# A change to a kernel

A Trainium2 kernel in Tile. Each change is traced through the code before it is run; then its result is given, and at the end why.

## The inputs

From the reference program:

~~~python
D_MODEL = 1024
BATCH = 1
SEQ = 2048
DEPTH = 1
HEAD_DIM = 64
FOX_HEADS = 8
DIFF_HEADS = 4
FOX_WIDTH = FOX_HEADS * HEAD_DIM
DIFF_WIDTH = DIFF_HEADS * 2 * HEAD_DIM
MIX_WIDTH = FOX_WIDTH + DIFF_WIDTH
IN_WIDTH = 3 * FOX_WIDTH + FOX_HEADS + 3 * DIFF_WIDTH
D_FF = ((8 * D_MODEL // 3 + 255) // 256) * 256
BLOCK_Q = 128
EPS = 1e-6
kernel_name = "fox_diffattn_hybrid_adaln"
_drawn_inputs = setup_inputs
def setup_inputs(seed: int = 0) -> dict:
    key = jax.random.key(seed)
    ks = jax.random.split(key, 20)
    f32 = jnp.float32
    nrm = lambda k, shape, s: jax.random.normal(k, shape, f32) * s
    d = D_MODEL
    return {
        "x": nrm(ks[0], (BATCH, SEQ, d), 1.0),
        "c": nrm(ks[1], (BATCH, d), 1.0),
        "ln1_g": 1.0 + nrm(ks[2], (DEPTH, d), 0.02),
        "ln2_g": 1.0 + nrm(ks[3], (DEPTH, d), 0.02),
        "w_ada": nrm(ks[4], (DEPTH, d, 6 * d), 0.5 * d ** -0.5),
        "b_ada": nrm(ks[5], (DEPTH, 6 * d), 0.02),
        "w_in": nrm(ks[6], (DEPTH, d, IN_WIDTH), d ** -0.5),
        "b_f": 1.5 + nrm(ks[7], (DEPTH, FOX_HEADS), 0.1),
        "fox_qk_g": 1.0 + nrm(ks[8], (DEPTH, 2, HEAD_DIM), 0.02),
        "diff_qk_g": 1.0 + nrm(ks[9], (DEPTH, 2, HEAD_DIM), 0.02),
        "diff_lam": nrm(ks[10], (DEPTH, 4, HEAD_DIM), 0.1),
        "diff_norm_g": 1.0 + nrm(ks[11], (DEPTH, 2 * HEAD_DIM), 0.02),
        "w_out": nrm(ks[12], (DEPTH, MIX_WIDTH, d), MIX_WIDTH ** -0.5),
        "w_gate": nrm(ks[13], (DEPTH, d, D_FF), d ** -0.5),
        "w_up": nrm(ks[14], (DEPTH, d, D_FF), d ** -0.5),
        "w_down": nrm(ks[15], (DEPTH, D_FF, d), D_FF ** -0.5),
    }
def setup_inputs(seed=0):
    import zlib
    import numpy as np
    out = dict(_drawn_inputs(seed))
    spreads = {}
    factors = {'ln1_g': 8.0,
     'ln2_g': 8.0,
     'b_f': 8.0,
     'fox_qk_g': 8.0,
     'diff_qk_g': 8.0,
     'diff_lam': 3.723,
     'diff_norm_g': 26.131}
    for name, (base, spread) in spreads.items():
        noise = np.random.default_rng([zlib.crc32(name.encode()), seed]).standard_normal(out[name].shape)
        drawn = base * np.exp(spread * noise) if base else spread * noise
        out[name] = __import__('jax').numpy.asarray(drawn.astype(out[name].dtype))
    for name, factor in factors.items():
        out[name] = (out[name] * factor).astype(out[name].dtype)
    return out
~~~

## The kernel

This version passes the check below. Parts that the changes do not touch are left out, as marked.

~~~python
import math
import concourse.bass as bass
import concourse.tile as tile
from concourse import mybir
from concourse.bass_isa import ReduceOp
from concourse.masks import make_identity
from concourse._compat import with_exitstack
F32 = mybir.dt.float32
F16 = mybir.dt.float16
BF16 = mybir.dt.bfloat16
I32 = mybir.dt.int32
AF = mybir.ActivationFunctionType
ALU = mybir.AluOpType
AX = mybir.AxisListType
P = 128
S = 2048
D = 1024
NB = S // P
KT = D // P
HD = 64
DFF = 2816
NFF = DFF // P
CH = 2
NCHUNK = NFF // CH
QC = 512
NQ = S // QC
EPS = 1e-6
OUTSPLIT = (3, 6, 11)
OTAGS = ("ip", "mx")
PVLAG = 3
MXLEAD = 4
TAIL = 20
INBEG = 25
UPG = 80
SHARE = 0.8
FIRST = 2
EARLY = (5,)
FTAGS = ("mx", "st")
PTAGS = ("ip", "pv", "pv")
XFIRST = (0,)
QORDER = (0, 1, 2, 3)
HILO = ("AG",)
GUARD = 2.0**-17
EXPMASK = 0x7F800000
PSHIFT = 5.0 * math.log(2.0)
NEG = -1.0e30
LAM0 = 0.8 - 0.6 * math.exp(-0.3 * 0)
AUGC = (2.0**10, 2.0**-1, 2.0**-12)
GROUPS = [("diff", i) for i in range(4)] + [("fox", i) for i in range(4)]
@with_exitstack
def trunk(ctx, tc, t):
    nc = tc.nc
    const = ctx.enter_context(tc.tile_pool(name="const", bufs=1))
    big = ctx.enter_context(tc.tile_pool(name="big", bufs=1))
    tiny = ctx.enter_context(tc.tile_pool(name="tiny", bufs=1))
    ps = ctx.enter_context(tc.tile_pool(name="ps", bufs=1, space=bass.MemoryType.PSUM))
    dram = ctx.enter_context(tc.tile_pool(name="dram", bufs=1, space=bass.MemoryType.DRAM))
    V, A, G, T = nc.vector, nc.scalar, nc.gpsimd, nc.tensor
    PSB = {"ip": 1, "st": 2, "pv": 2, "mx": 3}
    def bank(tag, dt=F32):
        n = 512 if dt == F32 else 1024
        return ps.tile([P, n], dt, tag=tag, bufs=PSB[tag], name=f"ps_{tag}")
    def small(n, tag, bufs=3, dt=F32):
        return tiny.tile([P, n], dt, tag=tag, bufs=bufs, name=f"t_{tag}")
    cells = const.tile([P, 128], F32, tag="cells", name="cells")
    ncell = [0]
    def cell(n):
        ncell[0] += n
        return cells[:, ncell[0] - n : ncell[0]]
    def keep(n, name, dt=F32):
        return const.tile([P, n], dt, tag=name, name=name)
    A.preload_act_table_set("natural_log_exp_and_others") if hasattr(A, "preload_act_table_set") else None
    idf = const.tile([P, P], F32, tag="idf", name="idf")
    make_identity(nc, idf)
    idh = const.tile([P, P], F16, tag="idh", name="idh")
    V.tensor_copy(idh, idf)
    ones = const.tile([P, 1], F32, tag="ones", name="ones")
    V.memset(ones, 1.0)
    idb = const.tile([P, P], BF16, tag="idb", name="idb")
    V.tensor_copy(idb, idf)
    masks = const.tile([P, QC + P], BF16, tag="masks", name="masks")
    maskq, maskk = masks[:, 0:QC], masks[:, QC:]
    def rowmax(am):
        g = small(1, "cm", bufs=4)
        G.partition_all_reduce(g, am, channels=P, reduce_op=ReduceOp.max)
        return g
    def spread(g):
        return g
    def colmax(am):
        return spread(rowmax(am))
    def pow2(src, s, inv, factor=1.0, up=13):
        tmp = small(1, "p2a")
        V.tensor_scalar(out=tmp, in0=src, scalar1=factor, scalar2=GUARD, op0=ALU.mult, op1=ALU.max)
        e = small(1, "p2b", dt=I32)
        V.tensor_scalar(out=e, in0=tmp.bitcast(I32), scalar1=EXPMASK, scalar2=None, op0=ALU.bitwise_and)
        x = small(1, "p2c", dt=I32)
        V.tensor_scalar(out=x, in0=e, scalar1=EXPMASK, scalar2=None, op0=ALU.bitwise_xor)
        V.tensor_scalar(out=s, in0=x.bitcast(F32), scalar1=2.0**up, scalar2=None, op0=ALU.mult)
        V.tensor_scalar(out=inv, in0=e.bitcast(F32), scalar1=2.0 ** -(up + 1), scalar2=None, op0=ALU.mult)
    def absmax(src):
        am = small(1, "am")
        V.tensor_reduce(out=am, in_=src, op=ALU.max, axis=AX.X, apply_absolute_value=True)
        return am
    def rsqrt(v, out, n):
        l = small(n, f"rl{n}")
        A.activation(l, v, AF.Ln, bias=0.0, scale=1.0)
        y = small(n, f"ry{n}")
        A.activation(y, l, AF.Exp, bias=0.0, scale=-0.5)
        q = small(n, f"rq{n}")
        V.tensor_tensor(out=q, in0=y, in1=y, op=ALU.mult)
        V.tensor_tensor(out=q, in0=q, in1=v, op=ALU.mult)
        V.tensor_scalar(out=q, in0=q, scalar1=-0.5, scalar2=1.5, op0=ALU.mult, op1=ALU.add)
        V.tensor_tensor(out=out, in0=y, in1=q, op=ALU.mult)
    def cast_scaled(eng, out, in_, s):
        if eng == "A":
            A.activation(out, in_, AF.Copy, bias=0.0, scale=s)
        else:
            G.tensor_scalar(out=out, in0=in_, scalar1=s, scalar2=0.0, op0=ALU.mult, op1=ALU.add)
    def sub_scaled(out, in_, s, hi):
        V.scalar_tensor_tensor(out=out, in0=in_, scalar=s, in1=hi, op0=ALU.mult, op1=ALU.subtract)
# ... lines 121 to 126 left out
    V.tensor_scalar(out=ce, in0=ce, scalar1=1.0, scalar2=None, op0=ALU.add)
    V.reciprocal(out=ce, in_=ce)
    V.tensor_tensor(out=cond, in0=ct, in1=ce, op=ALU.mult)
    w1 = ctx.enter_context(tc.tile_pool(name="w1", bufs=1))
    def stage():
        return w1.tile([P, 1024], F32, tag="S", bufs=3, name="stg")
    def mtile():
        return big.tile([P, 4096], F32, tag="M", bufs=4, name="mt")
    def htile():
        return big.tile([P, 4096], F32, tag="H", bufs=4, name="ht")
    xcs = []
    def load_x(c, blocks=range(4)):
        if len(xcs) == c:
            xcs.append((mtile if c else htile)().rearrange("p (b n) -> p b n", b=4))
        for j in blocks:
            r0 = (4 * c + j) * P
            nc.sync.dma_start(xcs[c][:, j, :], t["x"][r0 : r0 + P, :])
    def modulation_scale(ab):
        am = cell(2)
        V.tensor_reduce(out=am, in_=ab.rearrange("p (a k) -> p a k", a=2), op=ALU.max, axis=AX.X, apply_absolute_value=True)
        hb = cell(1)
        V.tensor_tensor(out=hb, in0=am[:, 0:1], in1=am[:, 1:2], op=ALU.add)
        V.tensor_copy(hb, colmax(hb))
        s = cell(1)
        inv = cell(1)
        pow2(hb, s, inv, factor=33.0)
        V.tensor_scalar(out=ab, in0=ab, scalar1=s, scalar2=None, op0=ALU.mult)
        return hb, inv
    def ada_step(acc, m, k):
        if k == 0:
            V.tensor_scalar(out=acc, in0=m, scalar1=cond[:, 0:1], scalar2=None, op0=ALU.mult)
        else:
            V.scalar_tensor_tensor(out=acc, in0=m, scalar=cond[:, k : k + 1], in1=acc, op0=ALU.mult, op1=ALU.add)
    def ada_columns(acc, q, ab):
        b = bank("ip")
        for i in range(KT):
            T.matmul(b[:, i : i + 1], lhsT=acc[:, i * P : (i + 1) * P], rhs=ones[:, 0:1], start=(i == 0), stop=True, skip_group_check=True)
        bb = bada[:, q * KT : (q + 1) * KT]
        if q % 3 == 0:
            V.tensor_tensor(out=ab[:, KT:], in0=b[:, 0:KT], in1=bb, op=ALU.add)
        else:
            V.tensor_tensor(out=ab[:, 0:KT], in0=b[:, 0:KT], in1=bb, op=ALU.add)
            g = lng[:, (q // 3) * KT : (q // 3 + 1) * KT]
            V.scalar_tensor_tensor(out=ab[:, 0:KT], in0=ab[:, 0:KT], scalar=1.0, in1=g, op0=ALU.add, op1=ALU.mult)
    ab1 = cell(2 * KT)
    uh = w1.tile([P, 4, 512], F32, tag="UH", bufs=1, name="uh")
    turn = {"u": 0, "h": 0}
    os_ = w1.tile([P, 2, 512], F32, tag="O", bufs=1, name="os")
    oo, sqs = os_[:, 0].rearrange("p (j n) -> p j n", j=4), os_[:, 1]
    def next_u():
        turn["u"] ^= 1
        return uh[:, turn["u"], :]
    def next_hl():
        turn["h"] ^= 1
        return uh[:, 2 + turn["h"], :].bitcast(F16)
    def norm_rows(xt, y):
        ss = small(1, "nss")
        sq = sqs.bitcast(F16)
        A.activation(sq, xt, AF.Square, bias=0.0, scale=1.0, accum_out=ss)
        v = small(1, "nv")
        V.tensor_scalar(out=v, in0=ss, scalar1=1.0 / D, scalar2=EPS, op0=ALU.mult, op1=ALU.add)
        r = small(1, "nr")
        rsqrt(v, r, 1)
        G.tensor_scalar(out=y, in0=xt, scalar1=r, scalar2=0.0, op0=ALU.mult, op1=ALU.add)
# ... lines 191 to 204 left out
        G.tensor_scalar(out=h[:, :, 0, col : col + P], in0=t3, scalar1=1.0, scalar2=0.0, op0=ALU.mult, op1=ALU.add)
        V.tensor_tensor(out=h[:, :, 1, col : col + P], in0=t3, in1=h[:, :, 0, col : col + P], op=ALU.subtract)
# ... lines 207 to 219 left out
        V.tensor_scalar(out=dng, in0=rv[:, 256:384], scalar1=1.0 - LAM0, scalar2=None, op0=ALU.mult)
        V.tensor_reduce(out=dmax, in_=dng, op=ALU.max, axis=AX.X, apply_absolute_value=True)
# ... lines 222 to 224 left out
        V.tensor_tensor(out=lp, in0=lv4[:, :, 0, :], in1=lv4[:, :, 1, :], op=ALU.mult)
        l2 = cell(2)
        V.tensor_reduce(out=l2, in_=lp, op=ALU.add, axis=AX.X)
        A.activation(l2, l2, AF.Exp, bias=0.0, scale=1.0)
        V.scalar_tensor_tensor(out=nlam, in0=l2[:, 1:2], scalar=-LAM0, in1=l2[:, 0:1], op0=ALU.add, op1=ALU.subtract)
    mixed = dram.tile([S, D], F32, tag="mixed", name="mixed")
    grow = dram.tile([4, D], F32, tag="grow", name="grow")
    cumd = dram.tile([P, 6 * P], F16, tag="cumd", name="cumd")
    hts = []
    def first_norm(blk):
        xt = xcs[blk // 4][:, blk % 4, :]
        norm_rows(xt, xt)
    def first_hT(blk):
        t32 = uh[:, 2 * blk : 2 * blk + 2, :].rearrange("p a n -> p (a n)") if blk < 2 else stage()
        to_hT(xcs[blk // 4][:, blk % 4, :], ab1, hts[blk // 4], (blk % 4) * P, t32, FTAGS[blk % len(FTAGS)] if blk < 4 * FIRST + 4 else "mx")
    vbound = cell(1)
    fgl = keep(NB * 8, "fgl")
    def stage_w(g, res):
        pieces = [("q", 0, P), ("k", P, P), ("v", 2 * P, P)] + ([("f", 3 * P, 8)] if g == 0 else [])
        st, am, sc = {}, {}, {}
        def source(j):
            return t["w_in"][g * 3 + j] if j < 3 else t["w_fg"]
        def fetch(j):
            st[j] = (stage() if j < 3 else os_[:, 0])[:, 0 : KT * pieces[j][2]]
            nc.sync.dma_start(st[j], source(j))
        def bound(j):
            if "info" not in res:
                res["info"] = {"inv": small(4, "winv", bufs=2)}
            am[j] = colmax(absmax(st[j]))
            sc[j] = small(1, "ws", bufs=6)
            if pieces[j][0] == "v":
                res["info"]["gm"] = am[j]
            pow2(am[j], sc[j], res["info"]["inv"][:, j : j + 1])
        def fetch_half():
            a, b = stage(), stage()
            for j in range(3):
                st[j] = (a, a, b)[j][:, (j % 2) * 512 : (j % 2) * 512 + 512]
                nc.sync.dma_start(st[j], source(j)[:, 512:1024])
        def split(j, h):
            nm, c0, n = pieces[j]
            w4 = whalf(g, h)
            st3 = st[j].rearrange("p (k n) -> p k n", n=n)
            if st3.shape[1] == KT:
                st3 = st3[:, 4 * h : 4 * h + 4, :]
            cast_scaled("G" if g else "A", w4[:, :, 0, c0 : c0 + n], st3, sc[j])
            sub_scaled(w4[:, :, 1, c0 : c0 + n], st3, sc[j], w4[:, :, 0, c0 : c0 + n])
        steps = [[], [(0, fetch_half)]]
        for j in range(len(pieces)):
            steps[0] += [(0, lambda j=j: fetch(j)), (1, lambda j=j: bound(j)), (1, lambda j=j: split(j, 0))]
            if g == 0:
                steps[0].append((1, lambda j=j: split(j, 1)))
            else:
                steps[1].append((1, lambda j=j: split(j, 1)))
        if g:
            steps[0].append((0, lambda: stage_w_scales(g, res["info"])))
        return steps
    wbuf = w1.tile([P, 3, 4 * 2 * 392], F16, tag="W", bufs=1, name="wbuf")
    def whalf(g, h):
        return wbuf[:, (2 * g + h) % 3].rearrange("p (k s n) -> p k s n", k=4, s=2)
# ... lines 284 to 288 left out
        V.tensor_scalar(out=vb, in0=info["gm"], scalar1=hb1, scalar2=1050.0, op0=ALU.mult, op1=ALU.mult)
        info["vb"] = vb
        d2 = small(2, "d2", bufs=2)
        V.tensor_scalar(out=d2, in0=ws2[:, 0:2], scalar1=hinv1, scalar2=None, op0=ALU.mult)
        V.reciprocal(out=d2, in_=d2)
        V.tensor_tensor(out=d2, in0=d2, in1=d2, op=ALU.mult)
        eps8 = small(8, "eps8", bufs=2)
        V.tensor_scalar(out=eps8.rearrange("p (a b) -> p a b", a=2), in0=d2.unsqueeze(2).broadcast_to([P, 2, 4]), scalar1=EPS, scalar2=None, op0=ALU.mult)
# ... lines 297 to 302 left out
        V.tensor_scalar(out=dv, in0=sv, scalar1=ws2[:, 2:3], scalar2=hinv1, op0=ALU.mult, op1=ALU.mult)
# ... lines 304 to 313 left out
    vts = w1.tile([P, 2, NB, 260], F16, tag="V", bufs=1, name="vts")
    def group_tiles(g):
        kind, i = GROUPS[g]
        maps = []
        for m in range(2):
            mt = mtile().bitcast(F16).rearrange("p (c n) -> p c n", c=4)
            maps.append(mt)
            QA, K2 = mt[:, 2, :], mt[:, 3, :]
            if kind == "diff":
# ... lines 323 to 334 left out
    def xx(mt):
        return mt[:, 0:2].rearrange("p c n -> p (c n)").rearrange("p (b a n) -> p b a n", b=NB, a=2)
    def vviews(kind, vt):
        if kind == "fox":
            v4 = vt.rearrange("p b (h n) -> p b h n", h=2)
            return v4, HD
        return vt.rearrange("p b (h n) -> p b h n", h=1), 2 * HD
    def inproj_pair(g, res, b0):
        kind, i = GROUPS[g]
        N = 392 if g == 0 else 384
        st = {}
        def project(b):
            if b == 0:
                st["u"] = next_u().rearrange("p (a b n) -> p a b n", a=2, b=2)
                st["v"] = w1.tile([P, 2, P], F32, tag="v32", bufs=1, name="v32")
# ... lines 350 to 355 left out
            for k in range(KT):
                for n, (hs, ws) in enumerate(((0, 0), (0, 1), (1, 0))):
                    T.matmul(pt[:, 0:N], lhsT=h4[:, k, hs, c : c + P], rhs=w4[k // 4][:, k % 4, ws, 0:N], start=(k == 0 and n == 0), stop=(k == KT - 1 and n == 2))
            A.activation(st["u"][:, :, b, :], pt[:, 0 : 2 * P].rearrange("p (a n) -> p a n", a=2), AF.Copy, bias=0.0, scale=1.0)
            A.activation(st["v"][:, b, :], pt[:, 2 * P : 3 * P], AF.Copy, bias=0.0, scale=info["dv"])
            if g == 0:
                V.scalar_tensor_tensor(out=fgl[:, blk * 8 : blk * 8 + 8], in0=pt[:, 384:392], scalar=info["df"], in1=bfr, op0=ALU.mult, op1=ALU.add)
        def split():
# ... lines 364 to 386 left out
            H = 2 * HD // W
# ... lines 388 to 393 left out
        def turn():
            maps, hl = res["maps"], st["hl"]
            for m in range(2):
                nc.sync.dma_start(xx(maps[m])[:, b0 : b0 + 2].rearrange("p b a n -> p (b a) n"), hl[:, m], transpose=True)
            if b0 % 4 == 2:
                c0 = (b0 - 2) * P
                for m in range(2):
                    x4 = xx(maps[m])[:, b0 - 2 : b0 + 2]
                    nc.sync.dma_start(maps[m][0:HD, 2, c0 : c0 + QC].rearrange("p (b n) -> p b n", b=4), x4[0:HD, :, 0])
                    nc.sync.dma_start(maps[m][0:HD, 3, c0 : c0 + QC].rearrange("p (b n) -> p b n", b=4), x4[HD:P, :, 1])
        return [(1, lambda: project(0)), (1, lambda: project(1)), (0.2, split)], (0.1, turn)
    def decay():
        scr = stage()
        def tile_(name):
            i = "aez".index(name)
            return scr[:, i * P : (i + 1) * P]
        x = fgl
        a = tile_("a")
        V.scalar_tensor_tensor(out=a, in0=x, scalar=-1.0, in1=x, op0=ALU.mult, op1=ALU.max)
        e = tile_("e")
        A.activation(e, a, AF.Exp, bias=0.0, scale=-1.0)
        V.tensor_scalar(out=a, in0=e, scalar1=2.0, scalar2=None, op0=ALU.add)
        V.reciprocal(out=a, in_=a)
        V.tensor_tensor(out=e, in0=e, in1=a, op=ALU.mult)
        z = tile_("z")
        V.tensor_tensor(out=z, in0=e, in1=e, op=ALU.mult)
        V.tensor_scalar(out=a, in0=z, scalar1=1.0 / 17, scalar2=1.0 / 15, op0=ALU.mult, op1=ALU.add)
# ... lines 421 to 423 left out
        V.tensor_tensor(out=a, in0=a, in1=e, op=ALU.mult)
        V.tensor_scalar(out=z, in0=x, scalar1=0.0, scalar2=None, op0=ALU.min)
        V.scalar_tensor_tensor(out=a, in0=a, scalar=-2.0, in1=z, op0=ALU.mult, op1=ALU.add)
# ... lines 427 to 432 left out
        V.tensor_tensor_scan(out=a, data0=one, data1=e, initial=0.0, op0=ALU.mult, op1=ALU.add)
# ... lines 434 to 439 left out
        V.tensor_scalar(out=a, in0=a, scalar1=car, scalar2=None, op0=ALU.add)
# ... lines 441 to 447 left out
    def max_part(g, maps, m, qc, j, n, st):
        K = 67 if GROUPS[g][0] == "diff" else 71
        QA, K2 = maps[m][:, 2, :], maps[m][:, 3, :]
        if j == 0 and n == 0:
            st[qc, m] = small(4, "mrow", dt=F16)
        if n == 0:
# ... lines 454 to 468 left out
    def max_row(maps, m, qc, st):
        QA = maps[m][:, 2, :]
        row = st[qc, m]
        b = bank("mx")
        for j in range(4):
            T.matmul(b[64:65, j * P : (j + 1) * P], lhsT=row[:, j : j + 1], rhs=idh, start=True, stop=True, skip_group_check=True)
        A.activation(QA[64:65, qc * QC : (qc + 1) * QC], b[64:65, :], AF.Copy, bias=0.0, scale=1.0)
    cnt = [0]
    pxs = w1.tile([P, PVLAG + 1, 3 * QC // 2], F32, tag="PX", bufs=1, name="pxs")
    def new_pvs(kind):
        W = HD if kind == "fox" else P
        per = 4 if kind == "fox" else 2
        return [bank("pv")[:, 0 : per * (W + 1)].rearrange("p (j n) -> p j n", j=per) for _ in range(4 // per)]
    def scores(g, maps, m, qc, kb):
        kind, _ = GROUPS[g]
        K = 67 if kind == "diff" else 71
# ... lines 485 to 504 left out
        (V if hilo[1] == "V" else G).tensor_tensor(out=pl[:, c0:QC], in0=p32[:, c0:QC], in1=ph[:, c0:QC], op=ALU.subtract)
        return ph, pl
    def weigh(g, vt, m, qc, kb, pvs, ph, pl):
# ... lines 508 to 511 left out
        for j in range(max(0, kb - 4 * qc), 4):
            pv = pvs[j // per]
            jj = j % per
            lhs_h, lhs_l = ph[:, j * P : (j + 1) * P], pl[:, j * P : (j + 1) * P]
            first = kb == 0 and jj == 0
            end = kb == 4 * qc + j
            T.matmul(pv[:, jj, :], lhsT=lhs_h, rhs=v4[:, kb, h, 0 : W + 1], start=first, stop=False, skip_group_check=True)
# ... lines 519 to 537 left out
        V.tensor_scalar(out=r, in0=r, scalar1=svi, scalar2=nlam, op0=ALU.mult, op1=ALU.mult)
# ... lines 539 to 543 left out
        V.tensor_reduce(out=ss, in_=sq.rearrange("p (j n) -> p j n", j=4), op=ALU.add, axis=AX.X)
        V.tensor_scalar(out=ss, in0=ss, scalar1=1.0 / P, scalar2=EPS, op0=ALU.mult, op1=ALU.add)
        rr = small(4, "drr", bufs=2)
        rsqrt(ss, rr, 4)
        G.tensor_tensor(out=o, in0=o, in1=dng.unsqueeze(1).broadcast_to([P, 4, P]), op=ALU.mult)
        V.tensor_tensor(out=o, in0=o, in1=rr.unsqueeze(2).broadcast_to([P, 4, P]), op=ALU.mult)
    ctxs = [{} for _ in GROUPS]
    NG = len(GROUPS)
    def plan_attention():
        st = {}
        steps, units = [], []
        for g in range(NG):
            for qc in QORDER:
                for m in range(2):
                    steps.append((g, qc, m, len(units)))
                    units += [(g, qc, m, kb) for kb in range(4 * qc + 4)]
        def pv(g, qc, m, kb):
# ... lines 561 to 572 left out
        def sc(g, qc, m, kb):
            st["p", g, qc, m, kb] = scores(g, ctxs[g]["maps"], m, qc, kb)
        at = [[] for _ in range(len(units) + PVLAG)]
        for g, qc, m, u0 in steps:
            parts = [(j, c) for j in range(4) for c in range(qc + 1)]
            for k, (j, c) in enumerate(parts):
                at[max(0, u0 - MXLEAD - len(parts) + k)].append((0.5, lambda g=g, qc=qc, m=m, j=j, c=c: max_part(g, ctxs[g]["maps"], m, qc, j, c, st)))
            at[max(0, u0 - MXLEAD)].append((0, lambda g=g, qc=qc, m=m: max_row(ctxs[g]["maps"], m, qc, st)))
        per = len(units) // NG
        cuts = [[] for _ in range(NG)]
        for n in range(len(units) + PVLAG):
            items = cuts[min(n // per, NG - 1)]
            items.append(at[n])
            if n < len(units):
                g, qc, m, kb = units[n]
                w = (4 - max(0, kb - 4 * qc)) / 4
                items[-1].append((w, lambda u=units[n]: sc(*u)))
            if n >= PVLAG:
                g, qc, m, kb = units[n - PVLAG]
                w = (4 - max(0, kb - 4 * qc)) / 4
                if m == 1 and kb == 4 * qc + 3:
                    w = -w
                items[-1].append((w, lambda u=units[n - PVLAG]: pv(*u)))
        return cuts
    def in_projection_items(g):
        kind, i = GROUPS[g]
        res = ctxs[g]
        def begin():
            res["maps"], res["vt"] = group_tiles(g)
            v4, W = vviews(kind, res["vt"])
            G.memset(v4[:, :, :, W : W + 1], 1.0)
        items = [(0, begin)]
        late = None
        for b0 in range(0, NB, 2):
            its, end = inproj_pair(g, res, b0)
            items.append(its[0])
            if late:
                items.append(late)
            items += its[1:]
            late = end
        items.append(late)
        return stage_w(g, res), items
    def run(*streams):
        tot = [max(sum(abs(w) for w, _ in s), 1e-9) for s in streams]
        done = [0.0] * len(streams)
        pos = [0] * len(streams)
        while True:
            live = [i for i, x in enumerate(streams) if pos[i] < len(x)]
            if not live:
                return
            i = min(live, key=lambda i: done[i] / tot[i])
            w, f = streams[i][pos[i]]
            f()
            pos[i] += 1
            done[i] += abs(w)
    load, items = in_projection_items(0)
    acc1 = htile()
    mod1 = {}
    run(load[0][-4:])
    for q in range(2):
        for k in range(KT):
            if k % 4 == 0:
                m4 = mtile().rearrange("p (a n) -> p a n", a=4)
            m = m4[:, k % 4, :]
            nc.sync.dma_start(m, t["w_ada1"][k][:, q * D : (q + 1) * D])
            ada_step(acc1[:, q * D : (q + 1) * D], m, k)
        ada_columns(acc1[:, q * D : (q + 1) * D], q, ab1)
        if q == 0:
            load_x(0, XFIRST)
    for j in XFIRST:
        first_norm(j)
    mod1["hb"], mod1["inv"] = modulation_scale(ab1)
    run(load[0][:-4])
    load_x(0, [j for j in range(4) if j not in XFIRST])
    items[0][1]()
    stage_w_scales(0, ctxs[0]["info"])
    hts.append(htile())
    for j in range(4):
        if j not in XFIRST:
            first_norm(j)
    load_x(1)
    for j in range(4):
        first_hT(j)
    small_values()
    n = (len(items) - 1) // NQ
    def first_rows(c):
        if c >= NQ:
            return []
        rows = [(0, lambda: hts.append(htile()))]
        for j in range(4 * c, 4 * c + 4):
            rows.append((1, lambda j=j: first_norm(j)))
            rows.append((1, lambda j=j: first_hT(j)))
        if c + 1 < NQ:
            rows.insert(3, (0, lambda: load_x(c + 1)))
        return rows
    def first_items(c):
        return items[1 + c * n : 1 + (c + 1) * n] if c + 1 < NQ else items[1 + c * n :]
    for c in range(FIRST):
        run(first_items(c), first_rows(c + 1))
    def ada_items(q):
        st = {}
        def step(k):
            if k == 0:
                st["acc"] = stage()
            m = stage()
            nc.sync.dma_start(m, t["w_ada2"][k][:, q * D : (q + 1) * D])
            ada_step(st["acc"], m, k)
        def end():
            for i in range(2):
                b = bank("ip")
                c = slice(i * 512, (i + 1) * 512)
                T.matmul(b[0:1, :], lhsT=ones[:, 0:1], rhs=st["acc"][:, c], start=True, stop=True)
                gr = stage()[0:1, :].rearrange("p (a n) -> p a n", a=2)
                nc.sync.dma_start(gr, t["rows2"][q : q + 1, :, c])
                V.tensor_tensor(out=gr[:, 0], in0=gr[:, 0], in1=b[0:1, :], op=ALU.add)
                if q == 1:
                    V.scalar_tensor_tensor(out=gr[:, 0], in0=gr[:, 0], scalar=1.0, in1=gr[:, 1], op0=ALU.add, op1=ALU.mult)
                nc.sync.dma_start(grow[(3, 2, 0, 1)[q], c].unsqueeze(0), gr[:, 0])
        return [(3, lambda: None)] + [(1, lambda k=k: step(k)) for k in range(KT)] + [(1, end)]
    wod = dram.tile([KT, P, 2 * D], F16, tag="wod", name="wod")
    wo = {}
    def wo_begin():
        wo["g"] = w1.tile([P, D], F32, tag="S", bufs=3, name="grep1")
        nc.sync.dma_start(wo["g"], grow[0:1, :].broadcast_to([P, D]))
        wo["m"] = cell(KT)
    def wo_max(k):
        st = stage()
        nc.sync.dma_start(st, t["w_out"][k])
        G.tensor_tensor(out=st, in0=st, in1=wo["g"], op=ALU.mult)
        V.tensor_reduce(out=wo["m"][:, k : k + 1], in_=st, op=ALU.max, axis=AX.X, apply_absolute_value=True)
    def wo_scale():
        wmx = cell(1)
        V.tensor_reduce(out=wmx, in_=wo["m"], op=ALU.max, axis=AX.X)
        wo["s"] = cell(1)
        wo["i"] = cell(1)
        pow2(colmax(wmx), wo["s"], wo["i"])
    def wo_split(k):
        st = stage()
        nc.sync.dma_start(st, t["w_out"][k])
        G.tensor_tensor(out=st, in0=st, in1=wo["g"], op=ALU.mult)
        hl = stage().bitcast(F16).rearrange("p (s n) -> p s n", s=2)
        cast_scaled("A", hl[:, 0, :], st, wo["s"])
        sub_scaled(hl[:, 1, :], st, wo["s"], hl[:, 0, :])
        nc.sync.dma_start(wod[k], hl.rearrange("p s n -> p (s n)"))
    cuts = plan_attention()
    flat = lambda x: [i for u in x for i in u]
    loads = [in_projection_items(g) for g in range(1, NG)]
    run(loads[0][0][0])
    tails = {}
    def part(items, share):
        goal = share * sum(w for w, _ in items)
        n = 0
        while n < len(items) and goal > 0:
            goal -= items[n][0]
            n += 1
        return items[:n], items[n:]
    for g in range(NG - 1):
        other = ada_items(g) if g < 4 else []
        if g == 2:
            other = [(1, decay)] + other
        if g == 4:
            other = [(0, wo_begin)] + [(1, lambda k=k: wo_max(k)) for k in range(KT)] + [(0, wo_scale)]
        if g == 5:
            other = [(1, lambda k=k: wo_split(k)) for k in range(KT)]
        head, tails[g + 1] = part(loads[g][1], SHARE)
        if g:
            run(flat(cuts[g][:PVLAG]))
            run(flat(cuts[g][PVLAG:TAIL]), tails[g])
        else:
            at = [0] + list(EARLY) + [TAIL]
            for c in range(FIRST, NQ):
                run(flat(cuts[0][at[c - FIRST] : at[c - FIRST + 1]]), first_items(c), first_rows(c + 1))
        run(flat(cuts[g][TAIL:INBEG]), loads[g][0][1])
        run(flat(cuts[g][INBEG:]), head, other, loads[g + 1][0][0] if g + 1 < NG - 1 else [])
    run(flat(cuts[NG - 1][:PVLAG]))
    wo4 = []
    for h in range(2):
        w = mtile().bitcast(F16).rearrange("p (k s n) -> p k s n", k=4, s=2)
        wo4.append(w)
        for k in range(4):
            nc.sync.dma_start(w[:, k].rearrange("p s n -> p (s n)"), wod[h * 4 + k])
    sm = cell(1)
    smi = cell(1)
    mb = cell(1)
    V.scalar_tensor_tensor(out=mb, in0=dmax, scalar=11.5, in1=vbound, op0=ALU.mult, op1=ALU.max)
    pow2(mb, sm, smi)
    do = cell(1)
    V.tensor_tensor(out=do, in0=smi, in1=wo["i"], op=ALU.mult)
    mod = vts[:, 0].rearrange("p b n -> p (b n)")[:, 0:4096].bitcast(F32)
    nc.sync.dma_start(mod, grow[2:4, :].rearrange("a n -> (a n)").unsqueeze(0).broadcast_to([P, 2 * D]))
    inv2 = cell(1)
    def mod_scale():
        am = small(2, "am2", bufs=1)
        V.tensor_reduce(out=am, in_=mod.rearrange("p (a n) -> p a n", a=2), op=ALU.max, axis=AX.X, apply_absolute_value=True)
        hb = small(1, "hb2", bufs=1)
        V.tensor_tensor(out=hb, in0=am[:, 0:1], in1=am[:, 1:2], op=ALU.add)
        s = small(1, "hs2", bufs=1)
        pow2(hb, s, inv2, factor=33.0)
        G.tensor_scalar(out=mod, in0=mod, scalar1=s, scalar2=0.0, op0=ALU.mult, op1=ALU.add)
    mod_scale()
    mods = [mod]
    x1s = []
    h2s = []
    def out_proj(blk):
        if blk % 4 == 0:
            x1s.append((mtile if blk == 12 else htile)().rearrange("p (b n) -> p b n", b=4))
        x1 = x1s[-1]
        j = blk % 4
        rows = slice(blk * P, (blk + 1) * P)
        nc.sync.dma_start(x1[:, j, :], t["x"][rows, :])
        mt = stage()
        nc.sync.dma_start(mt, mixed[rows, :])
        mh, mT = scr[:, 0], scr[:, 1 + blk % 2].rearrange("p s (k n) -> p s k n", k=KT)
        cast_scaled("A", mh[:, 0, :], mt, sm)
        sub_scaled(mh[:, 1, :], mt, sm, mh[:, 0, :])
        nc.sync.dma_start(mT.rearrange("p s k n -> p (s k) n"), mh.rearrange("p s n -> p (s n)"), transpose=True)
        for n in range(2):
            b = bank(OTAGS[(2 * blk + n) % len(OTAGS)] if blk >= OUTSPLIT[2] else "ip")
            for k in range(KT):
                w3 = wo4[k // 4][:, k % 4]
                for z, (ms, ws) in enumerate(((0, 0), (0, 1), (1, 0))):
                    T.matmul(b, lhsT=mT[:, ms, k, :], rhs=w3[:, ws, n * 512 : (n + 1) * 512], start=(k == 0 and z == 0), stop=(k == KT - 1 and z == 2))
            xs = x1[:, j, n * 512 : (n + 1) * 512]
            V.scalar_tensor_tensor(out=xs, in0=b, scalar=do, in1=xs, op0=ALU.mult, op1=ALU.add)
        norm_scale(blk)
    r2 = cell(NB)
    def norm_scale(blk):
        ss = small(1, "nss")
        A.activation(wide[:, 4096:4608].bitcast(F16), x1s[blk // 4][:, blk % 4, :], AF.Square, bias=0.0, scale=1.0, accum_out=ss)
        v = small(1, "nv")
        V.tensor_scalar(out=v, in0=ss, scalar1=1.0 / D, scalar2=EPS, op0=ALU.mult, op1=ALU.add)
        rsqrt(v, r2[:, blk : blk + 1], 1)
    def norm2(blk):
        y, hl = stage(), stage()
        V.scalar_tensor_tensor(out=y, in0=x1s[blk // 4][:, blk % 4, :], scalar=r2[:, blk : blk + 1], in1=mods[-1][:, 0:D], op0=ALU.mult, op1=ALU.mult)
        G.tensor_tensor(out=y, in0=y, in1=mods[-1][:, D:], op=ALU.add)
        hl = hl.bitcast(F16).rearrange("p (k s n) -> p k s n", k=KT, s=2)
        y3 = y.rearrange("p (k n) -> p k n", k=KT)
        A.activation(hl[:, :, 0, :], y3, AF.Copy, bias=0.0, scale=1.0)
        V.tensor_tensor(out=hl[:, :, 1, :], in0=y3, in1=hl[:, :, 0, :], op=ALU.subtract)
        nc.sync.dma_start(h2view(blk // 4)[:, blk % 4], hl.rearrange("p k s n -> p (k s n)"), transpose=True)
    def h2view(tck):
        return h2s[tck].bitcast(F16).rearrange("p (b k n) -> p b k n", b=4, n=P)
    ends = []
    for n, u in enumerate(cuts[NG - 1]):
        ends += [n + 1] * sum(w < 0 for w, _ in u)
    ends = ends[-4:]
    last = cuts[NG - 1]
    outs = [(1, lambda blk=blk: out_proj(blk)) for blk in range(NB)]
    run(flat(last[PVLAG:TAIL]), tails[NG - 1])
    wide = w1.tile([P, 4704], F32, tag="W", bufs=1, name="wide")
    scr = wide[:, 0:3072].bitcast(F16).rearrange("p (a s n) -> p a s n", a=3, s=2)
    gub = w1.tile([P, 2048], F32, tag="UH", bufs=1, name="gub")
    gus = [gub]
    gm2 = cell(1)
    sets = [{"gu": [{} for _ in range(CH)], "dn": [{} for _ in range(CH)]} for _ in range(NCHUNK)]
    def gu_load(c, f, w):
        e = sets[c]["gu"][f]
        if w == 0:
            e["gi"] = small(2, "gi", bufs=5)
            e["g"] = gus[(c * CH + f) % 3].bitcast(F16).rearrange("p (w k s n) -> p w k s n", w=2, k=KT, s=2)
        e[w] = {"st": stage()}
        nc.sync.dma_start(e[w]["st"], t["w_gate" if w == 0 else "w_up"][c * CH + f])
        e[w]["am"] = absmax(e[w]["st"])
    def gu_row(c, f, w):
        e = sets[c]["gu"][f][w]
        e["am"] = rowmax(e["am"])
    def gu_scale(c, f, w):
        e = sets[c]["gu"][f]
        e[w]["s"] = small(1, "ws", bufs=6)
        inv = e["gi"][:, w : w + 1]
        pow2(spread(e[w]["am"]), e[w]["s"], inv)
        V.tensor_scalar(out=inv, in0=inv, scalar1=inv2, scalar2=None, op0=ALU.mult)
    def gu_split(c, f, w):
        e = sets[c]["gu"][f]
        st3 = e[w]["st"].rearrange("p (k n) -> p k n", k=KT)
        cast_scaled("A", e["g"][:, w, :, 0, :], st3, e[w]["s"])
        sub_scaled(e["g"][:, w, :, 1, :], st3, e[w]["s"], e["g"][:, w, :, 0, :])
    def dn_load(c, f):
        e = sets[c]
        if f == 0:
            e["dam"] = small(CH, "dam", bufs=2)
        e["dn"][f]["st"] = stage()
        nc.sync.dma_start(e["dn"][f]["st"], t["w_down"][c * CH + f])
        V.tensor_reduce(out=e["dam"][:, f : f + 1], in_=e["dn"][f]["st"], op=ALU.max, axis=AX.X, apply_absolute_value=True)
        G.tensor_tensor(out=e["dn"][f]["st"], in0=e["dn"][f]["st"], in1=grep2, op=ALU.mult)
    def dn_row(c):
        e = sets[c]
        am1 = small(1, "dam1", bufs=2)
        V.tensor_reduce(out=am1, in_=e["dam"], op=ALU.max, axis=AX.X)
        e["dam"] = rowmax(am1)
    def dn_scale(c):
        e = sets[c]
        dw = small(1, "dw", bufs=2)
        V.tensor_scalar(out=dw, in0=spread(e["dam"]), scalar1=gm2, scalar2=None, op0=ALU.mult)
        e["s"] = small(1, "dws", bufs=2)
        e["di"] = small(1, "di", bufs=3)
        pow2(dw, e["s"], e["di"])
    def dn_split(c, f):
        e = sets[c]["dn"][f]
        e["d"] = dnb[:, (c * CH + f) % 3]
        cast_scaled("A", e["d"][:, 0, :], e["st"], sets[c]["s"])
        sub_scaled(e["d"][:, 1, :], e["st"], sets[c]["s"], e["d"][:, 0, :])
    def gate_up(c, f, tck, w):
        e = sets[c]["gu"][f]
        h4 = h2view(tck)
        b = bank("st" if w == 0 else "pv")
        for k in range(KT):
            for z, (ws, hs) in enumerate(((0, 0), (0, 1), (1, 0))):
                T.matmul(b.rearrange("p (b n) -> p b n", b=4), lhsT=e["g"][:, w, k, ws, :], rhs=h4[:, :, 2 * k + hs, :], start=(k == 0 and z == 0), stop=(k == KT - 1 and z == 2))
        return b
    def swiglu(c, f, bs):
        gi = sets[c]["gu"][f]["gi"]
        a32 = act[:, 0].rearrange("p (f n) -> p f n", f=CH)
        A.activation(sls[:, f], bs[0], AF.Silu, bias=0.0, scale=gi[:, 0:1])
        V.scalar_tensor_tensor(out=a32[:, f, :], in0=bs[1], scalar=gi[:, 1:2], in1=sls[:, f], op0=ALU.mult, op1=ALU.mult)
    def act_row():
        return rowmax(absmax(act[:, 0]))
    def act_split(c, g):
        a32 = act[:, 0]
        s = small(1, "as", bufs=3)
        ai = small(1, "ai", bufs=3)
        pow2(spread(g), s, ai)
        V.tensor_tensor(out=ai, in0=ai, in1=sets[c]["di"], op=ALU.mult)
        nact[0] ^= 1
        aT = act[:, 1 + nact[0]].bitcast(F16).rearrange("p (s f n) -> p s f n", s=2, f=CH)
        hi, lo = (aT[:, z].rearrange("p f n -> p (f n)") for z in range(2))
        cast_scaled("A", hi, a32, s)
        sub_scaled(lo, a32, s, hi)
        return aT, ai
    def down(c, tck, j0, aT, ai):
        dn = [e["d"] for e in sets[c]["dn"]]
        for j in range(j0, j0 + 2):
            for n in range(2):
                b = bank("mx")
                for f in range(CH):
                    for z, (as_, ws) in enumerate(((0, 0), (0, 1), (1, 0))):
                        T.matmul(b, lhsT=aT[:, as_, f, j * P : (j + 1) * P], rhs=dn[f][:, ws, n * 512 : (n + 1) * 512], start=(f == 0 and z == 0), stop=(f == CH - 1 and z == 2))
                xs = x1s[tck][:, j, n * 512 : (n + 1) * 512]
                V.scalar_tensor_tensor(out=xs, in0=b, scalar=ai, in1=xs, op0=ALU.mult, op1=ALU.add)
            if c == NCHUNK - 1:
                blk = tck * 4 + j
                nc.sync.dma_start(t["out"][blk * P : (blk + 1) * P, :], x1s[tck][:, j, :])
    def first_weights():
        for w in range(2):
            gu_load(0, 0, w)
            gu_row(0, 0, w)
            gu_scale(0, 0, w)
            gu_split(0, 0, w)
    run(flat(last[TAIL : ends[1]]), outs[0 : OUTSPLIT[0]])
    run(flat(last[ends[1] : ends[2]]), outs[OUTSPLIT[0] : OUTSPLIT[1]])
    h2s.append(htile())
    early = [(1, lambda blk=blk: norm2(blk)) for blk in range(4)] + [(1, first_weights)]
    run(flat(last[ends[2] :]), outs[OUTSPLIT[1] : OUTSPLIT[2]], early)
    run(outs[OUTSPLIT[2] : 13])
    h2s.append(mtile())
    run(outs[13:], [(1, lambda blk=blk: norm2(blk)) for blk in range(4, 8)])
    grep2 = w1.tile([P, D], F32, tag="O", bufs=1, name="grep2")
    nc.sync.dma_start(grep2, grow[1:2, :].broadcast_to([P, D]))
    V.tensor_reduce(out=gm2, in_=grep2, op=ALU.max, axis=AX.X, apply_absolute_value=True)
    gum = mtile()
    gus += [gum[:, 0:2048], gum[:, 2048:4096]]
    nc.sync.dma_start(gus[2], mod)
    mods.append(gus[2])
    act = wide[:, 0:3072].rearrange("p (a n) -> p a n", a=3)
    sls = wide[:, 3072:4096].rearrange("p (f n) -> p f n", f=2)
    dnb = w1.tile([P, 3, 2, D], F16, tag="PX", bufs=1, name="dnb")
    nact = [0]
    for w in range(2):
        gu_load(0, 1, w)
        gu_row(0, 1, w)
        gu_scale(0, 1, w)
        gu_split(0, 1, w)
    for f in range(CH):
        dn_load(0, f)
    dn_row(0)
    dn_scale(0)
    for f in range(CH):
        dn_split(0, f)
    def weight_steps(c):
        n = c + 1
        st = [[] for _ in range(20)]
        if n < NCHUNK:
            plan = {
                0: (gu_load, 0, 0), 2: (gu_row, 0, 0), 3: (gu_scale, 0, 0), 4: (gu_split, 0, 0),
                1: (gu_load, 0, 1), 5: (gu_row, 0, 1), 6: (gu_scale, 0, 1), 7: (gu_split, 0, 1),
                8: (dn_load, 0), 9: (dn_load, 1), 10: (dn_row,), 11: (dn_scale,), 12: (dn_split, 0),
                13: (gu_load, 1, 0), 14: (gu_row, 1, 0), 15: (gu_scale, 1, 0), 16: (gu_split, 1, 0),
            }
            for k, (f, *a) in plan.items():
                st[k].append(lambda f=f, a=a: f(n, *a))
            for k, (f, *a) in {14: (gu_load, 1, 1), 15: (gu_row, 1, 1), 16: (gu_scale, 1, 1), 17: (gu_split, 1, 1), 18: (dn_split, 1)}.items():
                st[k].append(lambda f=f, a=a: f(n, *a))
        return st
    work = [(c, tck) for c in range(NCHUNK) for tck in range(NQ)]
    prev = None
    steps = [[] for _ in range(20)]
    for c, tck in work + [(NCHUNK, 0)]:
        late = []
        if tck == 0:
            late = steps[16:]
            steps = weight_steps(c)
        if c == 0 and tck == 0:
            for n in (2, 3):
                h2s.append(w1.tile([P, 4096], F32, tag="V", bufs=1, name="h2n") if n == 2 else mtile())
                for blk in range(4 * n, 4 * n + 4):
                    norm2(blk)
        more = c < NCHUNK
        bs = {}
        for q in range(4):
            if more:
                bs[q % 2] = gate_up(c, q // 2, tck, q % 2)
            if prev:
                if q == 0:
                    g = act_row()
                elif q == 1:
                    got = act_split(prev[0], g)
                else:
                    down(*prev, 2 * (q - 2), *got)
            if more and q % 2 == 1:
                swiglu(c, q // 2, bs)
            for f in steps[4 * tck + q] + (late[q] if late and q < 2 else []):
                f()
            if late and q == 3:
                for f in late[2]:
                    f()
        prev = (c, tck)
def kernel(**inputs):
    import numpy as np
    import concourse.bacc as _bacc
    import concourse.tile as _tile
    from concourse.bass_utils import run_bass_kernel_spmd as _run
    def arr(n):
        return np.asarray(inputs[n])
    x = arr("x").reshape(S, D)
    col = lambda a: np.ascontiguousarray(a.reshape(-1, P).T)
    w_ada = arr("w_ada")[0].reshape(KT, P, 6, D)
    b_ada = arr("b_ada")[0]
    w_in = arr("w_in")[0]
    blocks = []
    for kind, i in GROUPS:
        base = (1544, 2056, 2568) if kind == "diff" else (0, 512, 1024)
        blocks += [w_in[:, o + i * P : o + (i + 1) * P] for o in base]
    fold = lambda w: np.ascontiguousarray(w.reshape(KT, P, -1).transpose(1, 0, 2)).reshape(P, -1)
    ffold = lambda w: np.ascontiguousarray(w.reshape(KT, P, NFF, P).transpose(2, 1, 0, 3)).reshape(NFF, P, KT * P)
    pos = np.arange(S, dtype=np.float64)
    slopes = 2.0 ** (-8.0 * np.arange(1, 5) / 4)
    one = np.ones(S)
    augq_d = np.stack([np.stack([0 * one, one, -s * pos]) for s in slopes])
    augk_d = np.stack([np.stack([-one, s * pos, one]) for s in slopes])
    augc = np.stack([0 * one] + [c * one for c in AUGC] + [-one])
    hb = np.arange(P)
    sel = ((hb[:, None] // 16 == hb[None, :] // 16) & (hb[:, None] < hb[None, :]))
    maskq = np.where(hb[None, :] > hb[:, None], NEG, 0.0)
    f32 = np.float32
    data = {
        "x": x,
        "cols": np.concatenate([col(arr(n)) for n in ("c", "ln1_g", "ln2_g")] + [col(b_ada)[:, i * KT : (i + 1) * KT] for i in (0, 1, 2, 3, 4, 5)], axis=1),
        "rows2": np.stack([np.stack([b_ada[i * D : (i + 1) * D], arr("ln2_g")[0]]) for i in (3, 4, 2, 5)]),
        "rows": np.concatenate([arr(n).ravel() for n in ("fox_qk_g", "diff_qk_g", "diff_norm_g", "diff_lam", "b_f")]).reshape(1, -1),
        "w_ada1": np.ascontiguousarray(w_ada[:, :, 0:2]).reshape(KT, P, 2 * D),
        "w_ada2": np.ascontiguousarray(w_ada[:, :, [3, 4, 2, 5]]).reshape(KT, P, 4 * D),
        "w_in": np.stack([fold(b) for b in blocks]),
        "w_fg": fold(w_in[:, 1536:1544]),
        "w_out": arr("w_out")[0].reshape(KT, P, D),
        "w_gate": ffold(arr("w_gate")[0]),
        "w_up": ffold(arr("w_up")[0]),
        "w_down": arr("w_down")[0].reshape(NFF, P, D),
        "augq_d": augq_d.astype(np.float16),
        "augk_d": augk_d.astype(np.float16),
        "augc": augc.astype(np.float16),
        "sel": sel.astype(f32),
        "masks": np.concatenate([np.zeros((P, QC - P)), maskq, maskq.T], axis=1).astype(mybir.dt.np(BF16)),
    }
    nc = _bacc.Bacc("TRN2", target_bir_lowering=False, num_devices=1)
    arrays, t = {}, {}
    for name, a in data.items():
        a = np.ascontiguousarray(a)
        arrays[f"in_{name}_dram"] = a
        t[name] = nc.dram_tensor(f"in_{name}_dram", a.shape, mybir.dt.from_np(a.dtype), kind="ExternalInput").ap()
    t["out"] = nc.dram_tensor("out_0_dram", (S, D), F32, kind="ExternalOutput").ap()
    with _tile.TileContext(nc, schedule_with_timeline_sim=True) as tc:
        trunk(tc, t)
    r = _run(nc, [arrays], core_ids=[0])
    return np.asarray(r.results[0]["out_0_dram"]).reshape(1, S, D)
~~~

## The check

Each version is built for the chip and then run in the instruction-level simulator with its race detector on. The run must end, and the outputs must be finite and agree with the reference within bounds. A version can fail by a data race, a semaphore race, a deadlock, NaN or inf, wrong values, a read of memory that it has not written, or a refusal by the build. The simulator fills memory that was never written with NaN and refuses most reads of bytes that still belong to an earlier tile. Tile gives a tile its slot at its first write; tiles of one tag take their slots in the order in which the code first writes them, while other ready work may be reordered; a deadlock over slots is found when the kernel is built.

## Change 1, to the kernel above

~~~diff
--- before.py
+++ after.py
@@ -805,7 +805,7 @@
     def norm2(blk):
         y, hl = stage(), stage()
         V.scalar_tensor_tensor(out=y, in0=x1s[blk // 4][:, blk % 4, :], scalar=r2[:, blk : blk + 1], in1=mods[-1][:, 0:D], op0=ALU.mult, op1=ALU.mult)
-        G.tensor_tensor(out=y, in0=y, in1=mods[-1][:, D:], op=ALU.add)
+        V.tensor_tensor(out=y, in0=y, in1=mods[-1][:, D:], op=ALU.add)
         hl = hl.bitcast(F16).rearrange("p (k s n) -> p k s n", k=KT, s=2)
         y3 = y.rearrange("p (k n) -> p k n", k=KT)
         A.activation(hl[:, :, 0, :], y3, AF.Copy, bias=0.0, scale=1.0)
@@ -953,15 +953,19 @@
         n = c + 1
         st = [[] for _ in range(20)]
         if n < NCHUNK:
-            plan = {
-                0: (gu_load, 0, 0), 2: (gu_row, 0, 0), 3: (gu_scale, 0, 0), 4: (gu_split, 0, 0),
-                1: (gu_load, 0, 1), 5: (gu_row, 0, 1), 6: (gu_scale, 0, 1), 7: (gu_split, 0, 1),
-                8: (dn_load, 0), 9: (dn_load, 1), 10: (dn_row,), 11: (dn_scale,), 12: (dn_split, 0),
-                13: (gu_load, 1, 0), 14: (gu_row, 1, 0), 15: (gu_scale, 1, 0), 16: (gu_split, 1, 0),
-            }
-            for k, (f, *a) in plan.items():
-                st[k].append(lambda f=f, a=a: f(n, *a))
-            for k, (f, *a) in {14: (gu_load, 1, 1), 15: (gu_row, 1, 1), 16: (gu_scale, 1, 1), 17: (gu_split, 1, 1), 18: (dn_split, 1)}.items():
+            head = [
+                (0, gu_load, 0, 0), (1, gu_load, 0, 1), (2, gu_row, 0, 0), (3, gu_scale, 0, 0), (4, gu_split, 0, 0),
+                (5, gu_row, 0, 1), (6, gu_scale, 0, 1), (7, gu_split, 0, 1),
+                (8, dn_load, 0), (9, dn_load, 1), (10, dn_row), (11, dn_scale), (12, dn_split, 0),
+            ]
+            if c == 0:
+                at = (8, 8, 9, 9, 9, 9, 10, 10, 10, 11, 11, 12, 12)
+                head = [(k, *h[1:]) for k, h in zip(at, head)]
+            tail = [
+                (13, gu_load, 1, 0), (14, gu_row, 1, 0), (14, gu_load, 1, 1), (15, gu_scale, 1, 0), (15, gu_row, 1, 1),
+                (16, gu_split, 1, 0), (16, gu_scale, 1, 1), (17, gu_split, 1, 1), (18, dn_split, 1),
+            ]
+            for k, f, *a in head + tail:
                 st[k].append(lambda f=f, a=a: f(n, *a))
         return st
     work = [(c, tck) for c in range(NCHUNK) for tck in range(NQ)]
@@ -972,11 +976,6 @@
         if tck == 0:
             late = steps[16:]
             steps = weight_steps(c)
-        if c == 0 and tck == 0:
-            for n in (2, 3):
-                h2s.append(w1.tile([P, 4096], F32, tag="V", bufs=1, name="h2n") if n == 2 else mtile())
-                for blk in range(4 * n, 4 * n + 4):
-                    norm2(blk)
         more = c < NCHUNK
         bs = {}
         for q in range(4):
@@ -991,6 +990,10 @@
                     down(*prev, 2 * (q - 2), *got)
             if more and q % 2 == 1:
                 swiglu(c, q // 2, bs)
+            if c == 0 and tck < 2:
+                if q == 0:
+                    h2s.append(mtile() if tck else w1.tile([P, 4096], F32, tag="V", bufs=1, name="h2n"))
+                norm2(8 + 4 * tck + q)
             for f in steps[4 * tck + q] + (late[q] if late and q < 2 else []):
                 f()
             if late and q == 3:
~~~

### Trace

1. The diff, hunk by hunk.
- Hunk 1: in `norm2`, the add `y = y + mods[-1][:, D:]` moves from GpSimd to VectorE. It touches a tile of tag "S" and `mod` or `gus[2]`.
- Hunk 2: `weight_steps` becomes two lists, `head` and `tail`. For `c == 0` the head steps move to indices 8 to 12. It touches tag "S" (3 slots), `gus`, `dnb` and the small tags.
- Hunk 3: the block that made `h2s[2]` ("h2n", tag "V") and `h2s[3]` (tag "M") and ran `norm2(8..15)` before the loop body is removed.
- Hunk 4: those calls return inside the `q` loop: `tck` 0 makes h2n and runs blocks 8 to 11, `tck` 1 makes the "M" tile and runs blocks 12 to 15.

2. Hunk 1. All three operands are fp32 SBUF tiles of 128 partitions starting at partition 0. The Trainium skill page "VectorE: DVE Perf Modes" ties the hang to two SBUF inputs starting in different quadrants; both start in quadrant 0. The preceding VectorE instruction writes `y`, and Tile tracks that read-after-write on the tile. The operand is legal.

3. Hunk 2 for c ≥ 1. Old step 14 held `gu_row 1,0` then `gu_load 1,1`; step 15 `gu_scale 1,0` then `gu_row 1,1`; step 16 `gu_split 1,0` then `gu_scale 1,1`. The `tail` list gives the same order. Steps 0 to 12 match the old keys one for one. Nothing changes for c from 1 to 10.

4. Hunk 2 for c = 0 (n = 1). `at` has 13 entries, `head` has 13. The result:
- step 8 (tck 2, q 0): `gu_load(1,0,0)`, `gu_load(1,0,1)`
- step 9: row, scale, split of w 0, row of w 1
- step 10: scale, split of w 1, `dn_load(1,0)`
- step 11: `dn_load(1,1)`, `dn_row`
- step 12 (tck 3, q 0): `dn_scale`, `dn_split(1,0)`

Each producer still precedes its consumer in the list. `gate_up(1,0,0,0)` first reads `e["g"]` at c = 1, after step 10.

5. Does a weight split overwrite the modulation before `norm2` has read it? `mods[-1]` is `gus[2]`, filled by `nc.sync.dma_start(gus[2], mod)`. `gu_load` picks `gus[(c * CH + f) % 3]`, which for (1, 0) is index 2. So `gu_split(1,0,0)` writes `e["g"][:, 0]`, the first 2048 fp16 values, 4096 bytes, exactly `mods[-1][:, 0:D]`; w = 1 covers `[:, D:]`. The last `norm2` is block 8 + 4 + 3 = 15 at tck 1, q 3, index 7. The first split sits at index 9. Reads precede the overwrite in code order, and Tile orders the write after them. The line `at = (8, 8, 9, ...)` closes this.

6. Are `h2s` tiles written before `gate_up` reads them? `h2s` has two entries before the loop. At tck 0, q 0 the append gives index 2 and `norm2(8)` uses `h2view(8 // 4)` = 2. Blocks 9, 10, 11 fill j = 1, 2, 3. At tck 1 index 3 is appended and blocks 12 to 15 fill it. `gate_up(0, ·, 2, ·)` comes at tck 2 and reads all four blocks, written during tck 0; tck 3 reads those of tck 1. Every read has its write earlier in the code.

7. Does `down` alter `x1s` before `norm2` reads it? At (0, 0) `prev` is None. At (0, 1) `down` updates `x1s[0]` while `norm2` reads `x1s[3]`. `x1s[2]` is updated at (0, 3) and `x1s[3]` at (1, 0), both after index 7. `x1s[0]` and `x1s[1]` were normalised before the loop. `r2` columns 8 to 15 were written by `norm_scale` in `out_proj`. The residual is read unmodified.

8. Tag "V", one slot. h2n needs the slot of `vts`, whose last printed reader is `dma_start(gus[2], mod)`, before the loop. That DMA waits only on `gum`'s slot and on `mod_scale`, neither dependent on loop work. The other readers of `vts`, those in `weigh` (partly left out and untouched) among them, also come before the loop; attention is issued wholly before it. The first write of h2n moves later, behind `gate_up(0,0,0,0)`, which only loosens the wait.

9. Tag "M", four slots. Order of the late tiles: `wo4[0]`, `wo4[1]`, `x1s[3]`, `h2s[1]`, `gum`, `h2s[3]`. The last four live to the end; `gum` and `h2s[3]` need the two `wo4` slots, released after `out_proj(15)`'s matmuls. The order of first writes is unchanged: `gum` by the DMA into `gus[2]`, then `h2s[3]` by `norm2(12)`. Four live tiles fit four slots. No tile is new, so space is the same.

10. Tag "S", three slots, where moved users now interleave. Entering the loop, all staged tiles of chunk 0 have been split. Indices 0 to 7 contain no weight steps, so only `norm2` uses the tag: `y` then `hl`, two at a time, each released by the subtract and the transpose DMA within the same call. From index 8: A = load w 0, B = load w 1 (two live); step 9 splits A; step 10 splits B, then C = `dn_load 0`; step 11 D; step 12 splits C; step 13 E = `gu_load(1,1,0)`; step 14 F. Live then are D, E, F: three, F taking the slot C released. E and F split at steps 16 and 17, D at 18, as before. No allocation waits on a reader written after it, so no cycle forms. Under the old indices A and B would have been held across `norm2`'s pair; the shift removes that.

11. Small tags. "gi" (5 slots), "ws" (6), "am" (3), "cm" (4), "dam", "di" are allocated in the same relative order among weight steps. Against `act_row`: at tck 2 q 0 its "am" comes first and is consumed at once by `rowmax`, then two from step 8: at most three held. "cm": `g` of `act_row` lasts to q 1, two from step 9, one from `dn_row` at step 11 consumed at step 12, with the next `g` alongside. Never above four. `norm2` allocates none.

12. `dnb` slot for `dn_split(1,0)` is (2 + 0) % 3 = 2, unused by chunk 0 (slots 0, 1), still at step 12.

13. Engine neighbours and transposes. The VectorE work of `norm2` now sits between `swiglu`, `act_split` and `down` evacuations; it depends only on `x1s`, `r2`, `gus[2]` and "S" slots, none produced by later code. All transposes stay on `nc.sync`. The Trainium skill page "DMA: Bandwidth & Descriptors" warns of corruption between two transposing streams; transposes issued from SP form one stream. `norm2` touches no PSUM bank, and ScalarE's `Copy` writes SBUF only.

14. Weighing. No certain fault was found. The riskiest new access is `norm2(15)` reading `gus[2]` shortly before `gu_split(1,0,0)` overwrites it, closed by `at` placing that split at index 9. A slot deadlock on "S" from scheduler ordering is the next risk, and step 10 counts at most three live tiles. The arithmetic is the same fp32 add. The version is expected to pass.

Verdict before the run: it passes the check (chance of passing: 88 in 100).

### Result

The version passed the check.

## Why change 1 passed

A near version deadlocked:

~~~text
DeadlockException: Deadlock detected!
Tile stg_22987 (needed by I-22990, InstActivation from kernel.py::811) is waiting for a slot of tag 'S' of pool 'w1' (bufs=3); all of that tag's slots are held by stg_22919, stg_22957, stg_22986.
If the tiles on a line above must be live at the same time, raise bufs= for their tag or give some of them another tag.
  line 1053, in kernel: with _tile.TileContext(nc, schedule_with_timeline_sim=True) as tc:
~~~

From that version to this one:

~~~diff
--- before.py
+++ after.py
@@ -954,13 +954,17 @@
         st = [[] for _ in range(20)]
         if n < NCHUNK:
-            plan = {
-                0: (gu_load, 0, 0), 2: (gu_row, 0, 0), 3: (gu_scale, 0, 0), 4: (gu_split, 0, 0),
-                1: (gu_load, 0, 1), 5: (gu_row, 0, 1), 6: (gu_scale, 0, 1), 7: (gu_split, 0, 1),
-                8: (dn_load, 0), 9: (dn_load, 1), 10: (dn_row,), 11: (dn_scale,), 12: (dn_split, 0),
-                13: (gu_load, 1, 0), 14: (gu_row, 1, 0), 15: (gu_scale, 1, 0), 16: (gu_split, 1, 0),
-            }
-            for k, (f, *a) in plan.items():
-                st[k].append(lambda f=f, a=a: f(n, *a))
-            for k, (f, *a) in {14: (gu_load, 1, 1), 15: (gu_row, 1, 1), 16: (gu_scale, 1, 1), 17: (gu_split, 1, 1), 18: (dn_split, 1)}.items():
+            head = [
+                (0, gu_load, 0, 0), (1, gu_load, 0, 1), (2, gu_row, 0, 0), (3, gu_scale, 0, 0), (4, gu_split, 0, 0),
+                (5, gu_row, 0, 1), (6, gu_scale, 0, 1), (7, gu_split, 0, 1),
+                (8, dn_load, 0), (9, dn_load, 1), (10, dn_row), (11, dn_scale), (12, dn_split, 0),
+            ]
+            if c == 0:
+                at = (8, 8, 9, 9, 9, 9, 10, 10, 10, 11, 11, 12, 12)
+                head = [(k, *h[1:]) for k, h in zip(at, head)]
+            tail = [
+                (13, gu_load, 1, 0), (14, gu_row, 1, 0), (14, gu_load, 1, 1), (15, gu_scale, 1, 0), (15, gu_row, 1, 1),
+                (16, gu_split, 1, 0), (16, gu_scale, 1, 1), (17, gu_split, 1, 1), (18, dn_split, 1),
+            ]
+            for k, f, *a in head + tail:
                 st[k].append(lambda f=f, a=a: f(n, *a))
         return st
~~~

Tag "S" has `bufs=3`, and `norm2` needs two slots at once: `y, hl = stage(), stage()`. With `norm2` inside the loop at indices 0 to 7, at most one other "S" tile whose release must itself wait on later calls of `norm2` may be held there (rule from the code; the message fits it).

The near version kept `gu_load` at steps 0 and 1, split only at steps 4 and 7. At index 2, `norm2(10)` finds both weight tiles held, `y` takes the third slot, and `hl`, first written by `A.activation(hl[:, :, 0, :], ...)`, has none. This fits the message: stg_22987, needed by an InstActivation, waits; stg_22986 is likely `y`, and stg_22919 and stg_22957 likely the two loads. Reordering cannot free them: `gu_split` for chunk 1 writes `gus[(c * CH + f) % 3]` = `gus[2]` = `mods[-1]`, so it follows the reads by `norm2(11)` and `norm2(12)`, whose tiles queue behind `hl`. The build found the cycle, so no program reached a chip.

`at = (8, 8, 9, ...)` puts the first load at index 8, after `norm2(15)` at index 7. It also puts the overwrite of `gus[2]` at index 9; under the old plan blocks 13 to 15 would have read weights as modulation (not run).

The trace in hindsight. Step 10 decided it: no weight steps at indices 0 to 7, so only `norm2`'s two tiles use "S", and it named the old indices as the danger. Step 5 closed the overwrite of `gus[2]` with the same `at` line.

One sentence of step 10 is false: "No allocation waits on a reader written after it". At c = 1, tck 0, q 0 the loop runs `steps[4 * tck + q]` before `late[q]`, so `gu_load(2,0,0)` asks for an "S" slot while D, E and F are held and waits for E's split (step 16), which is written after it; at q 1 `gu_load(2,0,1)` waits in the same way for F's split. The count of three that step 14 cites stops short of this. No cycle forms, because those splits need nothing from the waiting loads, and the passing kernel before the change had the same order. The other steps hold.

Step 8 rested on the partly left-out `weigh` for some of the other readers of `vts`; step 13's single transpose stream covers the printed DMAs alone. The clean build settles step 14's doubt about a slot deadlock on "S". The near version shows that the "S" count, ranked second there, is what fails first without `at`.

To carry over. When a routine that holds two tiles of a tag is moved into a loop with staged loads of the same tag, count the live tiles at each index against `bufs`, and check whether the step that releases a held tile must itself wait on later calls of the moved routine.
